# A change to a kernel

A Trainium2 kernel in raw Bass. Each change is traced through the code before it is run; then its result is given, and at the end why.

## The inputs

From the reference program:

~~~python
D_MODEL = 1024
BATCH = 1
SEQ = 512
DEPTH = 1
PLE_DIM = 256
HEAD_DIM = 64
D_CONF = 3 * D_MODEL // 8
D_SHORT = 3 * D_MODEL // 8
D_POOL = D_MODEL - D_CONF - D_SHORT
D_IN = 2 * D_CONF + 3 * D_SHORT + D_POOL
IN_SPLITS = tuple(int(v) for v in np.cumsum([D_CONF, D_CONF, D_SHORT, D_SHORT, D_SHORT]))
CONF_KERNEL = 31
SHORT_KERNEL = 3
POOL_WINDOWS = (2, 4, 8, 16)
N_POOL_GROUPS = len(POOL_WINDOWS)
POOL_GROUP = D_POOL // N_POOL_GROUPS
N_EXPERTS = 32
TOP_K = 4
D_EXPERT = D_MODEL
SWIGLU_LIMIT = 7.0
SWIGLU_ALPHA = 1.702
MOE_BLOCK = 128
LN_EPS = 1e-5
DEEPNORM_ALPHA = float((2 * DEPTH) ** 0.25)
DEEPNORM_BETA = float((8 * DEPTH) ** -0.25)
ATTN_WIDTH = D_MODEL // 2
ATTN_HEADS = 8
ATTN_HEAD_DIM = ATTN_WIDTH // ATTN_HEADS
DILATED_PAIRS = ((128, 1), (512, 4), (2048, 16))
ATTN_BLOCK = 128
ROPE_THETA = 10000.0
HGRN_WIDTH = D_MODEL - ATTN_WIDTH
HGRN_EXPAND = 128
HGRN_HEADS = HGRN_WIDTH // HGRN_EXPAND
HGRN_CHUNK = 16
NORM_EPS = 1e-6
def setup_inputs(seed=0):
    out = dict(first_inputs(seed))
    for name, value in second_inputs(seed + 1).items():
        if name != "x":
            out[name + "_2"] = value
    return out
def setup_inputs(seed=0):
    import zlib
    import numpy as np
    out = dict(_drawn_inputs(seed))
    spreads = {}
    factors = {'conv_a_b': 2.698,
     'ln_a_b': 3.908,
     'router_b': 2.71,
     'b_gate_up': 7.932,
     'b_down': 5.238,
     'norm1_w_2': 4.296,
     'hgrn_norm_w_2': 6.846,
     'norm2_w_2': 13.47,
     'final_norm_w_2': 7.444}
    for name, (base, spread) in spreads.items():
        noise = np.random.default_rng([zlib.crc32(name.encode()), seed]).standard_normal(out[name].shape)
        drawn = base * np.exp(spread * noise) if base else spread * noise
        out[name] = __import__('jax').numpy.asarray(drawn.astype(out[name].dtype))
    for name, factor in factors.items():
        out[name] = (out[name] * factor).astype(out[name].dtype)
    return out
~~~

## The kernel

This version passes the check below. Parts that the changes do not touch are left out, as marked.

~~~python
from contextlib import ExitStack
import numpy as np
import concourse.bass as bass
from concourse import mybir
ALU = mybir.AluOpType
ACT = mybir.ActivationFunctionType
AX = mybir.AxisListType
F32 = mybir.dt.float32
F32R = mybir.dt.float32r
I32 = mybir.dt.int32
U32 = mybir.dt.uint32
P = 128
S = 512
D = 1024
KT = D // P
TT = S // P
# ... lines 17 to 31 left out
BLOCKS = (S * TOPK + E * (CAP - 1)) // CAP
TABLE = BLOCKS + 4
LEAST_BLOCKS = -(-S * TOPK // CAP)
MAX_PER_EXPERT = -(-S // CAP)
META = 64
NB_META = 57
META_T = META - 1
META_LAST = META - 2
CHUNKS = 2
ROUNDS = 3
GU_PIECES = 8
PIECES = 12
# ... lines 44 to 49 stand in the diff
HEADS = 8
DH = 64
SCALE = DH ** -0.5
HG_HEADS = 4
LEVELS = 9
AHEAD = 4
TILE_LEVELS = 7
VT_STEPS = [3 * KT, 3 * KT + 4, 4 * KT] + [4 * KT + (3 * n + 1) // 2 for n in range(1, 22)] + [8 * KT] * 9
VT_ORDER = [(g, k) for g in range(4) for k in range(KT)] \
    + [(g, k) for half in range(2) for g in (4, 5) for k in range(4 * half, 4 * half + 4)] \
    + [(g, k) for g in (6, 7) for k in range(KT)]
VT_DONE = [next(u for u in range(HEADS * TT) if VT_STEPS[u + 1] > VT_ORDER.index((g, KT - 1))) for g in range(3, 8)]
# ... lines 62 to 66 left out
CH = 4096
HW = CH // 2
# ... lines 69 to 76 left out
AT_ROW = [q * S - P * (q * (q - 1) // 2) for q in range(TT + 1)]
AT_HEAD = AT_ROW[TT]
FFN_HALVES = FFN_T + FFN_T // 2
FRAW = 3
FPAIRS = 3
# ... lines 82 to 101 left out
def build(nc, a):
    ctx = ExitStack()
    with ctx:
        def sb(name, shape, dt=F32):
            return ctx.enter_context(nc.sbuf_tensor(name, shape, dt))
        def sem(name):
            return ctx.enter_context(nc.semaphore(name))
        parts = [CH, CH, CH, CH, 2 * CH]
        with ExitStack() as alias:
            ring_r = [alias.enter_context(nc.sbuf_tensor(f"ring_r{n}", [P, w], F32R)) for n, w in enumerate(parts)]
# ... lines 112 to 114 left out
        room = sb("room", [P, 24576])
# ... lines 116 to 126 left out
        bank = [ctx.enter_context(nc.psum_tensor(f"bank{i}", [P, 512], F32)) for i in range(8)]
        def v(at, n):
            return room[:, at:at + n]
        def vr(at, n):
            return room_r[:, at:at + n]
        def ring_at(at, n, of=None):
            q = min(at // CH, 4)
            return (ring if of is None else of)[q][:, at - q * CH:at - q * CH + n]
        def slot(n):
            return ring_at(n * CH, CH)
# ... lines 137 to 141 left out
        before = cst[:, 2 * P:3 * P]
        xT = v(0, KT * S).rearrange("p (k t) -> p k t", k=KT)
        x_hi = ring_at(5 * CH, KT * S, ring_r).rearrange("p (k t) -> p k t", k=KT)
        x_lo = ring_at(4 * CH, KT * S, ring_r).rearrange("p (k t) -> p k t", k=KT)
        zw_raw = [None, slot(1), slot(3), slot(0), ring_at(CH, KT * P)]
        zw_lo = [None, ring_at(CH, CH, ring_r), ring_at(3 * CH, CH, ring_r), ring_at(0, CH, ring_r), ring_at(CH, KT * P, ring_r)]
        zw_hi = [None, ring_at(2 * CH, CH, ring_r), vr(20480, CH), vr(0, CH), ring_at(CH + KT * P, KT * P, ring_r)]
# ... lines 149 to 154 left out
        invcnt = v(17036, 2 * S).rearrange("p (i t) -> p i t", i=2)
        pwin = v(18060, 2 * PP).rearrange("p (i t) -> p i t", i=2)
        mu_a = v(19116, S)
        rs_a = v(19628, S)
        AV, AG, CG, BV, BG, PL = [0, 2, 4], [1, 3, 5], [6, 8, 10], [7, 9, 11], [14, 15, 16], [12, 13]
        mixT = [z[:, j, :] for j in AV + BG + PL]
        SPLIT = [0, 1, 2, 6, 7]
        mixT_hi = {k: vr(n * S, S) for n, k in enumerate(SPLIT)}
        mixT_lo = {k: vr(4096 + (AV + BG + PL)[k] * S, S) for k in SPLIT}
        WO_ROWS = [slice(6 * 512, 8 * 512), slice(0, 3 * 512)]
        wo_raw = [slot(2), slot(3)]
        wo_hi = [ring_at(n * CH, CH, ring_r) for n in range(2)]
        wo_lo = [ring_at(n * CH, CH, ring_r) for n in (2, 3)]
# ... lines 168 to 173 stand in the diff
        bdn = v(11264, D)
        GT = v(9216, S)
        oh = v(9728, TT * TOPK * E).rearrange("p (i k e) -> p i k e", i=TT, k=TOPK)
        ohw = v(10240, TT * TOPK * E).rearrange("p (i k e) -> p i k e", i=TT, k=TOPK)
        mask = v(10752, TT * E).rearrange("p (i e) -> p i e", i=TT)
        gmat = v(10880, TT * E).rearrange("p (i e) -> p i e", i=TT)
        pos = v(11008, TT * E).rearrange("p (i e) -> p i e", i=TT)
        logit = v(11136, TT * E).rearrange("p (i e) -> p i e", i=TT)
        cmp_be = v(4096, NB_META * E)
        plet = v(6656, S)
        lgT = v(6016, S)
        braw = v(20480, 4 * 512)
        bias_tab = vr(12288, 4 * 512)
        sel_cur = vr(7680, P)
        spare_cols = vr(0, 4 * KT * P).rearrange("p (k s) -> p k s", k=4 * KT)[:, :, CAP:P]
        sel_all = v(7808, NB_META)
        xg = v(4096, D)
        xT_hi = vr(0, KT * P).rearrange("p (k s) -> p k s", k=KT)
        xT_lo = vr(1024, KT * P).rearrange("p (k s) -> p k s", k=KT)
# ... lines 193 to 195 left out
        actT_hi = vr(2048, KT * P).rearrange("p (k s) -> p k s", k=KT)
        actT_lo = vr(3072, KT * P).rearrange("p (k s) -> p k s", k=KT)
        y_sb = v(8192, D)
        raw_w = [ring_at(n * HW, HW) for n in range(PIECES)]
        w_lo = [ring_at(n * HW, HW, ring_r) for n in range(PIECES)]
        w_hi = [vr(at, HW) for at in (20480, 22528, 14336, 9216)]
# ... lines 202 to 221 left out
        uT_hi = vr(0, KT * S).rearrange("p (k t) -> p k t", k=KT)
        uT_lo = [ring_at(4 * CH + HG_HEADS * AT_HEAD + n * S, S, ring_r) for n in range(6)] \
            + [ring_at(3 * CH + n * S, S, ring_r) for n in (0, 7)]
# ... lines 225 to 235 left out
        AT = ring_at(4 * CH, HG_HEADS * AT_HEAD)
        c2 = slot(3)
# ... lines 238 to 244 left out
        mixed_lo = [rowvec_r[:, k * S:(k + 1) * S] for k in range(4)] + [vr(k * S, S) for k in range(HG_HEADS)]
        mixed_hi = [vr(15616, S), ring_at(3 * CH + 7 * S, S, ring_r), None, None] + [vr(8192 + k * S, S) for k in range(HG_HEADS)]
        hg_lo, hg_hi = (vr(at, HG_HEADS * S).rearrange("p (h t) -> p h t", h=HG_HEADS) for at in (0, 8192))
        wo_rows = [slice(0, 2 * S), slice(4 * S, 8 * S)]
        wo2_raw = [slot(2), slot(1)]
        wo2_lo = [ring_at(n * CH, CH, ring_r) for n in (2, 1)]
        wo2_hi = [[vr(2048 + n * 1024, 2 * S), vr(4096 + n * 2048, 4 * S)] for n in range(2)]
# ... lines 252 to 258 left out
        un2 = ring_at(4 * CH, CH).rearrange("p (i d) -> p i d", i=TT)
        u2T_hi = vr(0, KT * S).rearrange("p (k t) -> p k t", k=KT)
        u2T_lo = vr(20480, KT * S).rearrange("p (k t) -> p k t", k=KT)
        p_hi = [ring_at(n * CH, HW, ring_r) for n in range(RING2)]
        p_raw = [ring_at(n * CH + HW, HW) for n in range(RING2)]
        p_lo = [ring_at(n * CH + HW, HW, ring_r) for n in range(RING2)]
        fraw_w = [ring_at(n * HW, HW) for n in (0, 1, 6)]
        fpair = [ring_at(n * CH, CH, ring_r) for n in (5, 1, 2)]
        f_hi = [q[:, 0:HW] for q in fpair]
        f_lo = [q[:, HW:CH] for q in fpair]
        kt_hi, kt_lo = (ring_at(at, 4 * S, ring_r).rearrange("p (k t) -> p k t", k=4) for at in (4 * CH, 4 * CH + HW))
# ... lines 270 to 275 left out
        names = """xT_in consts_in xtok_in start_in ln_rows_in late_in table_zeroed h_out scattered y_out z_ready z_evac
            pads_ready conv_ready sq_ready mean_ready var_ready std_ready ln_a_ready sgl_ready pool_in_ready
            pool_ready short_ready zhi_done zlo_done lgT_ready pool_out_ready mixT_ready mix_ready mix_evac v1_ready s1_ready hn_ready hT_done_a
            hT_done_v hnT_ready h_ready router_ready mask_ready pos_ready e_ready ex_ready meta_ready dest_ready
            gm_ready gT_ready GT_ready pleg_ready plep_ready ple_parts ple_evac bdn_ready bdn_done idx_in sum_begun
# ... lines 281 to 290 left out
        raw_in = [sem(f"raw_in{n}") for n in range(PIECES)]
# ... lines 292 to 297 left out
        def chunk_cols(n):
            return {4: KT * P, 9: 2 * D}.get(n, CH)
        def chunk(eng, n):
            q = PRE_SLOT[n]
            eng.wait_ge(chunk_in[q], 16 * PRE_SLOT[0:n + 1].count(q))
            return slot(q)
        def after(b, s):
            return b * PIECES + (s + 1)
# ... lines 306 to 310 left out
        def at_cols(h, q, t, n):
            if t == q * P:
                at = (h * TT + q) * P
            else:
                at = HG_HEADS * S + h * (AT_HEAD - S) + AT_ROW[q] - q * P + t - (q + 1) * P
            return AT[:, at:at + n]
# ... lines 317 to 319 left out
        def out_rows(eng, n):
            q = 2 - n
            eng.wait_ge(chunk_in[q], 16 * (PRE_SLOT.count(q) + len(range(q, HALVES, RING2)) + 1))
            return slot(q).rearrange("p (k c) -> p k c", k=KT)
# ... lines 324 to 331 left out
        def _(sp):
            x_rows = a["xT"].rearrange("p (k t) -> p k t", k=KT)
            sp.dma_start(xT[:, 0:2, :], x_rows[:, 0:2, :]).then_inc(s["start_in"], 16)
            sp.dma_start(slot(0)[:, 0:CH // 4], a["wd"][0, :, 0:CH // 4]).then_inc(s["start_in"], 16)
            sp.dma_start(xT[:, 2:KT, :], x_rows[:, 2:KT, :]).then_inc(s["xT_in"], 16)
            sp.dma_start(slot(0)[:, CH // 4:CH // 2], a["wd"][0, :, CH // 4:CH // 2]).then_inc(s["xT_in"], 16)
            sp.dma_start(slot(0)[:, CH // 2:CH], a["wd"][0, :, CH // 2:CH]).then_inc(chunk_in[0], 16)
            for n in range(1, PRE):
                if n == 2:
                    sp.wait_ge(s["consts_in"], 16 * 9)
                if n in pre_used:
                    sp.wait_ge(s[pre_used[n][0]], pre_used[n][1])
                sp.dma_start(slot(PRE_SLOT[n])[:, 0:chunk_cols(n)], a["wd"][n, :, 0:chunk_cols(n)])\
                  .then_inc(chunk_in[PRE_SLOT[n]], 16)
            sp.wait_ge(s["meta_ready"], 3)
            T = sp.value_load(meta[0:1, META_T:META_T + 1], min_val=LEAST_BLOCKS, max_val=BLOCKS)
# ... lines 348 to 360 stand in the diff
            sp.wait_ge(s["h_ready"], 2 * TT)
            sp.dma_start(rowvec[:, 0:D], a["rows"][2:3, :].broadcast_to([P, D])).then_inc(s["ln_rows_in"], 16)
            sp.dma_start(rowvec[:, D:2 * D], a["rows"][3:4, :].broadcast_to([P, D])).then_inc(s["ln_rows_in"], 16)
            def more_loads(b):
                with sp.If(b[0] < T):
                    block_loads(b[0], False)
                    if b[1:]:
                        more_loads(b[1:])
            with sp.Fori(1, BLOCKS, ROUNDS) as b:
                more_loads([b + q for q in range(ROUNDS)])
            for n in range(HALVES):
                if n < RING2:
                    sp.wait_ge(s["used"], last * PIECES + (PLACE[2 * n + 1] + 1))
# ... lines 374 to 380 left out
                if n == 2:
                    sp.wait_ge(s["used"], last * PIECES + (PLACE[7] + 1))
# ... lines 383 to 385 left out
            for n in range(2):
                sp.wait_ge(s["vt_ready"], 4 + 4 * n)
                sp.dma_start(slot(2 - n), a["wo"][n]).then_inc(chunk_in[2 - n], 16)
            for f in range(FFN_HALVES):
                if f == 0:
                    sp.wait_ge(s["vt_ready"], 8)
                elif f == 2:
                    sp.wait_ge(s["sc_done"], HEADS * TT)
                    sp.wait_ge(s["oT_ready"], TT)
                elif f >= FRAW:
# ... lines 396 to 403 left out
            for n in range(2):
                part = slice(n * 512, (n + 1) * 512)
                sp.wait_ge(s["out_ready"], TT + n)
                sp.dma_start(a["out"][(TT - 1) * P:TT * P, part], outt[:, TT - 1, part]).then_inc(s["out_written"], 16)
            sp.wait_ge(s["out_written"], 16 * (TT + 1))
        @block.gpsimd
        def _(pool):
# ... lines 411 to 463 left out
            def block_pool(b, first):
# ... lines 465 to 467 left out
                if not first:
# ... lines 469 to 474 left out
            for i in range(TT):
                if i == TT - 1:
                    pool.wait_ge(s["pleg_ready"], 2 * TT)
# ... lines 478 to 491 left out
        def _(act):
# ... lines 493 to 502 left out
            def z_hi(c):
                chunk(act, c)
                act.activation(zw_hi[c], zw_raw[c], ACT.Copy).then_inc(s["zhi_done"], 1)
            act.wait_ge(s["xT_in"], 32)
            act.activation(x_hi[:, 0:KT // 2, :], xT[:, 0:KT // 2, :], ACT.Copy).then_inc(s["zhi_done"], 1)
            act.activation(x_hi[:, KT // 2:KT, :], xT[:, KT // 2:KT, :], ACT.Copy).then_inc(s["zhi_done"], 1)
            z_hi(1)
            for j in range(17):
# ... lines 511 to 514 left out
                act.activation(dst, bank[j % 4][:, :], ACT.Sigmoid if j in AG else ACT.Copy).then_inc(s["z_evac"], 1)
# ... lines 516 to 521 left out
            for rows in WO_ROWS:
                for n in range(2):
                    chunk(act, 5 + n)
                    act.activation(wo_hi[n][:, rows], wo_raw[n][:, rows], ACT.Copy).then_inc(s["zhi_done"], 1)
            def mix_hi(k):
                act.activation(mixT_hi[k], mixT[k], ACT.Copy).then_inc(s["zhi_done"], 1)
# ... lines 528 to 532 left out
            for i in range(2):
                act.wait_ge(s["pool_out_ready"], i + 1)
                act.activation(z[:, PL[i], :], bank[6 + i][:, :], ACT.Copy, scale=pcol("pool_scale", i))\
# ... lines 536 to 544 left out
                mix_hi(i)
            for i in range(TT):
                act.wait_ge(s["v1_ready"], i + 1)
                act.activation(rstd[:, i:i + 1], mva[:, i, 1:2], ACT.Sqrt, bias=eps_ln).then_inc(s["s1_ready"], 1)
            act.wait_ge(s["mix_ready"], 2 * TT)
            act.dma_start(pT, a["pT"].rearrange("p (k t) -> p k t", k=2)).then_inc(s["late_in"], 16)
            act.dma_start(bdn[0:E, :], a["bdn"]).then_inc(s["late_in"], 16)
            for k in range(0, KT, 2):
                act.wait_ge(s["hnT_ready"], k + 1)
                act.activation(hT[:, k, :], bank[k][:, :], ACT.Identity, bias=pcol("ln1_b", k), scale=pcol("ln1_g", k))\
                   .then_inc(s["hT_done_a"], 1)
            act.wait_ge(s["router_ready"], 1)
# ... lines 557 to 562 stand in the diff
                    act.wait_ge(s["used"], after(end, PIECES + s_ - 4))
                elif not first or s_ >= 8:
                    act.wait_ge(s["used"], after(b, s_ - 4))
                elif s_ == 0:
                    act.wait_ge(s["bias_split"], 1)
                elif s_ == 1:
                    act.wait_ge(s["ple_evac"], 2 * TT)
                elif s_ in (4, 5):
                    act.wait_ge(s["used"], s_ - 3)
                elif s_ == 6:
                    act.wait_ge(s["plep_ready"], 2 * TT)
                elif s_ == 7:
                    act.wait_ge(s["bdn_ready"], 2 * TT)
                act.activation(w_hi[s_ % PAIRS], raw_w[ORDER[s_]], ACT.Copy)\
                   .then_inc(s["hi_done"], counted(first or end is not None, s_))
            def ple_gate(g):
                act.wait_ge(s["pleg_ready"], g + 1)
# ... lines 580 to 583 left out
                act.activation(pproj[g % 4], bank[3 + g % 2][:, :], ACT.Copy).then_inc(s["ple_parts"], 1)
            act.wait_ge(s["h_ready"], 2 * TT)
            act.wait_ge(s["hnT_ready"], KT)
            def gathered_hi(b):
                act.wait_ge(s["xt_ready"], b + 1)
                for q in range(2):
                    ins = act.activation(xT_hi[:, 4 * q:4 * q + 4, 0:CAP],
                                         xt_bank(b, q)[:, 0:4 * CAP].rearrange("p (k s) -> p k s", k=4), ACT.Copy)
                ins.then_inc(s["x_hi"], 1)
            for g in range(2 * TT):
                if g == 2 * TT - 1:
                    act.wait_ge(s["pleg_ready"], 2 * TT)
# ... lines 596 to 599 left out
                if g == 2:
                    act.wait_ge(s["gT_ready"], 1)
                    act.activation(GT[0:E, :], bank[6][0:E, :], ACT.Copy).then_inc(s["GT_ready"], 1)
                if g == 1:
                    act.wait_ge(s["bias_one"], 1)
                    act.activation(bias_tab, braw, ACT.Copy).then_inc(s["bias_hi"], 1)
# ... lines 606 to 612 left out
            def turned_hi(b, c):
                act.wait_ge(s["turned"], b * CHUNKS + (c + 1))
                act.activation(actT_hi[:, 4 * c:4 * c + 4, 0:CAP],
                               bank[4 + c][:, 0:4 * CAP].rearrange("p (k s) -> p k s", k=4), ACT.Copy)\
                   .then_inc(s["act_hi"], 1)
            def outputs(b):
                act.wait_ge(s["used"], after(b + 1, 3))
                act.wait_ge(s["idx_kept"], b * 2 + 2)
                for n in range(2):
                    act.activation(y_sb[0:CAP, n * 512:(n + 1) * 512], bank[6 + n][0:CAP, :], ACT.Copy,
                                   scale=gate_cur[0:CAP, :]).then_inc(s["y_copied"], 1)
            def first_chunk(b, first=False):
                sigmoids(b, 0)
                split_hi(b, 9, first)
                split_hi(b, 10, first)
                turned_hi(b, 0)
                split_hi(b, 11, first)
# ... lines 630 to 633 left out
            def half_hi(h):
                half_in(act, h)
                act.activation(p_hi[h % RING2], p_raw[h % RING2], ACT.Copy).then_inc(s["fhi_done"], 1)
# ... lines 637 to 675 left out
            def normed(i):
                act.wait_ge(s["x2_ready"], X2_ROOT[i])
                act.activation(un[:, i, :], h2[:, i, :], ACT.Copy, scale=rstd[:, 4 + i:5 + i]).then_inc(s["un_ready"], 1)
# ... lines 679 to 688 left out
            for k in range(KT):
                act.wait_ge(s["unT_ready"], k + 1)
                act.activation(uT_hi[:, k, :], bank[k][:, :], ACT.Copy, scale=pcol("norm1", k)).then_inc(s["uT_done_a"], 1)
# ... lines 692 to 694 left out
            for j in range(20):
# ... lines 696 to 698 left out
                elif j < 8:
                    act.activation(hF[:, (j - 4) * S:(j - 3) * S], bank[j % 2][:, :], ACT.Sigmoid).then_inc(s["hsig_ready"], 1)
                elif j < 12:
                    act.activation(hG[:, j - 8, :], bank[j % 2][:, :], ACT.Sigmoid).then_inc(s["hsig_ready"], 1)
                else:
# ... lines 704 to 706 left out
                    act.activation(raw[:, m % 2, :], bank[j % 2][:, :], ACT.Copy).then_inc(s["p_evac"], 1)
# ... lines 708 to 713 left out
            def vt_out(g):
# ... lines 715 to 717 left out
                act.activation(v_tok[:, g, :] if g < 4 else i_tok[:, g - 4, :], bank[6 + g % 2][:, :], ACT.Copy)\
                   .then_inc(s["vt_evac"], 1)
            def probs_out(u):
# ... lines 721 to 724 left out
                act.activation(pTa[i], bank[2 + u % 2][:, 0:(i + 1) * P], ACT.Copy).then_inc(s["pt_evac"], 1)
            def head_out(h):
                act.wait_ge(s["pv_ready"], TT * (h + 1))
                lo = (h % 2) * DH
                act.activation(mix_att[lo:lo + DH, h // 2, :], bank[5][lo:lo + DH, :], ACT.Copy)\
                   .then_inc(s["pv_evac"], 1)
            def hgrn_evac(j):
# ... lines 732 to 734 left out
                act.activation(on[:, j, :], bank[6 + j % 2][:, :], ACT.Copy)
# ... lines 736 to 746 left out
            def wo_part_hi(q, n):
                out_rows(act, n)
                act.activation(wo2_hi[n][q], wo2_raw[n][:, wo_rows[q]], ACT.Copy).then_inc(s["fhi_done"], 1)
            def head_pair_hi(k):
                act.wait_ge(s["pv_evac"], 2 * k + 2)
                act.activation(mixed_hi[k], mixed[k], ACT.Copy).then_inc(s["fhi_done"], 1)
# ... lines 753 to 758 left out
            for u in range(HEADS * TT):
                h, i = divmod(u, TT)
# ... lines 761 to 775 left out
                elif u in WO_AT[2:4]:
# ... lines 777 to 784 left out
            for j in range(TT):
                act.wait_ge(s["hmix_ready"], j + 1)
                act.activation(hg_hi[:, :, j * P:(j + 1) * P], mix_hg[:, :, j * P:(j + 1) * P], ACT.Copy).then_inc(s["fhi_done"], 1)
            def ffn_hi(f):
# ... lines 789 to 791 left out
                elif f >= 1:
                    act.wait_ge(s["o2_ready"], 2 * TT)
                act.activation(f_hi[f % FPAIRS], fraw_w[f % FRAW], ACT.Copy).then_inc(s["fhi_done"], 1)
            def tile_hi(k):
# ... lines 796 to 798 left out
                act.activation(kt_hi[:, k % 4, :], fact[:, k, :], ACT.Copy).then_inc(s["kt_hi"], 1)
# ... lines 800 to 806 left out
            for k in range(KT):
                act.wait_ge(s["unT_ready"], KT + k + 1)
                act.activation(u2T_hi[:, k, :], bank[k][:, :], ACT.Copy, scale=pcol("norm2", k)).then_inc(s["u2T_hi"], 1)
# ... lines 810 to 840 left out
        def _(pe):
            def accumulate(out, pairs):
                n = len(pairs)
                for k, (lhsT, rhs) in enumerate(pairs):
                    ins = pe.matmul(out, lhsT, rhs, start=(k == 0), stop=(k == n - 1))
                return ins
            def product(out, x_hi, x_lo, w_hi, w_lo, start, stop):
                pe.matmul(out, x_hi, w_hi, start=start, stop=False, skip_group_check=True)
                pe.matmul(out, x_hi, w_lo, start=False, stop=False, skip_group_check=True)
                return pe.matmul(out, x_lo, w_hi, start=False, stop=stop, skip_group_check=True)
            pe.wait_ge(s["start_in"], 32)
            w0 = slot(0).rearrange("p (q k c) -> p q k c", q=2, k=KT)
# ... lines 853 to 862 left out
            chunk(pe, 0)
            for j in range(2, 4):
                first_tile(j, range(KT)).then_inc(s["z_ready"], 1)
            def z_tile(j):
                c = j // 4
                pe.wait_ge(s["zlo_done"], 2 + c)
                pe.wait_ge(s["z_evac"], j - 3)
                hi, lo = (w[c].rearrange("p (k c) -> p k c", k=KT) for w in (zw_hi, zw_lo))
                at = (j % 4) * P
                for k in range(KT):
                    ins = product(bank[j % 4][:, :], hi[:, k, at:at + P], lo[:, k, at:at + P], x_hi[:, k, :], x_lo[:, k, :],
                                  k == 0, k == KT - 1)
                ins.then_inc(s["z_ready"], 1)
            def mix(g, tiles):
                i, n = divmod(g, 2)
                w = chunk(pe, 5 + n).rearrange("p (k c) -> p k c", k=KT)
# ... lines 879 to 886 left out
            accumulate(bank[4][:, :], [(ones, z[:, t, :]) for t in AV]).then_inc(s["asum_ready"], 1)
# ... lines 888 to 893 left out
            accumulate(bank[5][:, :], [(ones, z[:, t, :]) for t in AG]).then_inc(s["var_ready"], 1)
            mix(4, range(NC_T, 2 * NC_T))
            for i in range(2):
                pe.wait_ge(s["pool_in_ready"], i + 1)
                accumulate(bank[6 + i][:, :], [(poolw[:, i, :], z[:, PL[i], :])]).then_inc(s["pool_out_ready"], 1)
            pe.wait_ge(s["std_ready"], 1)
            mix(5, range(NC_T, 2 * NC_T))
            def mix_split(g, tiles):
                i, n = divmod(g, 2)
                hi, lo = (w[n].rearrange("p (k c) -> p k c", k=KT) for w in (wo_hi, wo_lo))
                for k in tiles:
                    ins = product(bank[g][:, :], mixT_hi[k][:, i * P:(i + 1) * P], mixT_lo[k][:, i * P:(i + 1) * P],
                                  hi[:, k, :], lo[:, k, :], False, k == NC_T - 1)
# ... lines 907 to 910 left out
            pe.wait_ge(s["zlo_done"], 10)
            for g in range(2 * TT):
                mix_split(g, range(2 * NC_T, KT))
            pe.wait_ge(s["zlo_done"], 15)
            for g in range(2 * TT):
                mix_split(g, range(NC_T)).then_inc(s["mix_ready"], 1)
            pe.wait_ge(s["mix_evac"], 2 * TT)
            for i in range(TT):
                pe.wait_ge(s["hn_ready"], i + 1)
                for k in range(KT):
                    ins = pe.transpose(bank[k][:, i * P:(i + 1) * P], hn[:, i, k * P:(k + 1) * P], ident)
                    if i == TT - 1:
                        ins.then_inc(s["hnT_ready"], 1)
            pe.wait_ge(s["hT_done_a"], KT // 2)
# ... lines 925 to 931 stand in the diff
                accumulate(bank[3 + g % 2][:, :],
# ... lines 933 to 944 stand in the diff
            pe.wait_ge(s["late_in"], 32)
            ple_proj(0)
            pe.wait_ge(s["lgT_ready"], 1)
            for i in range(TT):
                ins = pe.transpose(bank[7][:, i * E:(i + 1) * E], lgT[0:E, i * P:(i + 1) * P], ident[0:E, 0:E])
            ins.then_inc(s["router_ready"], 1)
            ple_gate(0)
            pe.wait_ge(s["mask_ready"], 1)
            for i in range(TT):
                accumulate(bank[5][:, i * E:(i + 1) * E],
                           [(ones, mask[:, j, :]) for j in range(i)] + [(before, mask[:, i, :])])
            accumulate(bank[5][:, TT * E:(TT + 1) * E], [(ones, mask[:, j, :]) for j in range(TT)])\
                .then_inc(s["pos_ready"], 1)
# ... lines 958 to 968 left out
            def bias_down(g):
                i, n = divmod(g, 2)
# ... lines 971 to 976 left out
                accumulate(bdn_bank(g)[:, :], [(GT[0:E, i * P:(i + 1) * P], bdn[0:E, n * 512:(n + 1) * 512])])\
# ... lines 978 to 1006 left out
            def gate_up(b, s_, first=False):
                i = ORDER[s_]
                c, at = divmod(i, 4)
                pe.wait_ge(s["lo_done"], after(b, s_))
                hi, lo = (w.rearrange("p (k h n) -> p k h n", k=2, h=2) for w in (w_hi[s_ % PAIRS], w_lo[i]))
                for q in range(2):
                    k = 2 * at + q
                    for h in range(2):
                        ins = product(bank[2 * c + h][:, :], xT_hi[:, k, :], xT_lo[:, k, :],
                                      hi[:, q, h, :], lo[:, q, h, :], False, k == KT - 1)
                        if k == KT - 1 and h == 0:
                            ins.then_inc(s["gate_done"], 1)
                ins.then_inc(s["used"], counted(first, s_))
            def down(b, s_, edge=False):
# ... lines 1021 to 1023 left out
                hi, lo = (w.rearrange("p (r c) -> p r c", r=2) for w in (w_hi[s_ % PAIRS], w_lo[i]))
                for r in range(2):
                    k = 2 * d + r
                    for n in range(2):
                        ins = product(bank[6 + n][:, :], actT_hi[:, k, :], actT_lo[:, k, :],
                                      hi[:, r, n * 512:(n + 1) * 512], lo[:, r, n * 512:(n + 1) * 512],
# ... lines 1030 to 1035 left out
            def block_pe(b, first):
# ... lines 1037 to 1039 left out
                gate_up(b, 0, first)
                gate_up(b, 1, first)
                if not first:
# ... lines 1043 to 1045 left out
                if first:
# ... lines 1047 to 1055 left out
                if not first:
# ... lines 1057 to 1101 left out
            def p_tile(j):
                pe.wait_ge(s["flo_done"], j // 2 + 1)
                hi, lo = (w[j // 2 % RING2].rearrange("p (k c) -> p k c", k=KT) for w in (p_hi, p_lo))
                if 2 <= j < 6:
                    pe.wait_ge(s["p_evac_v"], j - 1)
                elif 6 <= j < 10:
                    pe.wait_ge(s["hsig_ready"], j - 1)
                elif 10 <= j < 14:
                    pe.wait_ge(s["p_evac_v"], j - 5)
                elif j >= 14:
                    pe.wait_ge(s["p_evac"], j - 13)
                c = (j % 2) * P
                for k in range(KT):
                    if j == 0:
                        pe.wait_ge(s["uT_done_v"], k + 1)
                    ins = product(bank[j % 2][:, :], hi[:, k, c:c + P], lo[:, k, c:c + P], uT_hi[:, k, :], uT_lo[k],
                                  k == 0, k == KT - 1)
                ins.then_inc(s["p_ready"], 1)
            def level(n):
# ... lines 1121 to 1125 left out
                for h in range(HG_HEADS):
                    q0 = h * S
                    if n <= TILE_LEVELS:
                        for j in range(TT):
                            at = q0 + j * P
                            ins = pe.matmul(bank[2 + h][:, j * P:(j + 1) * P], hK[:, at:at + P], hQ[:, at:at + P],
                                            start=True, stop=True)
                    elif n == TILE_LEVELS + 1:
                        for j in range(2):
                            at = q0 + 2 * j * P
                            ins = pe.matmul(bank[2 + h][:, j * P:(j + 1) * P], hK[:, at:at + P],
                                            hQ[:, at + P:at + 2 * P], start=True, stop=True)
# ... lines 1138 to 1149 left out
            def vt_step(n):
# ... lines 1151 to 1153 left out
                hi, lo = (w[h % RING2].rearrange("p (k c) -> p k c", k=4)[:, k % 4, :] for w in (p_hi, p_lo))
# ... lines 1155 to 1157 left out
                ins = product(bank[6 + g % 2][:, :], uT_hi[:, k, i * P:(i + 1) * P], uT_lo[k][:, i * P:(i + 1) * P], hi, lo,
# ... lines 1159 to 1178 left out
            def scores(u):
                h, i = divmod(u, TT)
                lo = (h % 2) * DH
# ... lines 1182 to 1184 left out
                pe.matmul(bank[u % 2][:, 0:(i + 1) * P], qkT[lo:lo + DH, m, i * P:(i + 1) * P],
                          qkT[lo:lo + DH, 4 + m, 0:(i + 1) * P], start=True, stop=True).then_inc(s["sc_ready"], 1)
            def probs_T(u):
                h, i = divmod(u, TT)
# ... lines 1189 to 1194 left out
            def values(u):
                h, i = divmod(u, TT)
                lo = (h % 2) * DH
# ... lines 1198 to 1200 left out
                for j in range(i + 1):
                    ins = pe.matmul(bank[5][lo:lo + DH, i * P:(i + 1) * P], v_tok[:, j, h * DH:(h + 1) * DH],
                                    pTa[i][:, j * P:(j + 1) * P], start=(j == 0), stop=(j == i), skip_group_check=True)
                ins.then_inc(s["pv_ready"], 1)
            def w_out(g, first, last):
                i, n = divmod(g, 2)
                w = out_rows(pe, n)
                for k in range(first, last):
                    at = slice(i * P, (i + 1) * P)
                    if k in OUT_HI:
                        q, r = (0, k) if k < 4 else (1, k - 4)
                        pe.wait_ge(s["flo_done"], HALVES + (4 if k < 4 else WO_PARTS))
                        ins = product(bank[g][:, :], mixed_hi[k][:, at], mixed_lo[k][:, at], wo2_hi[n][q][:, r * S:(r + 1) * S],
                                      wo2_lo[n][:, k * S:(k + 1) * S], k == 0, k == KT - 1)
                    else:
                        ins = pe.matmul(bank[g][:, :], mixed[k][:, at], w[:, k, :], start=False, stop=False, skip_group_check=True)
# ... lines 1217 to 1262 left out
            for f in range(FFN_T):
# ... lines 1264 to 1266 left out
                hi, lo = (w[f % FPAIRS].rearrange("p (k c) -> p k c", k=KT) for w in (f_hi, f_lo))
                for n in range(2):
                    for k in range(KT):
                        if f == 0 and n == 0:
                            pe.wait_ge(s["u2T_lo"], k + 1)
                        ins = product(bank[2 * (f % 2) + n][:, :], hi[:, k, n * P:(n + 1) * P], lo[:, k, n * P:(n + 1) * P],
# ... lines 1273 to 1275 left out
            def ffn_down(c, i, n):
                f = FFN_T + c
                hi, lo = (w[f % FPAIRS].rearrange("p (r c) -> p r c", r=2) for w in (f_hi, f_lo))
                for r in range(2):
                    k = 2 * c + r
                    ins = product(bank[2 * i + n][:, :], kt_hi[:, k % 4, i * P:(i + 1) * P],
                                  kt_lo[:, k % 4, i * P:(i + 1) * P], hi[:, r, n * 512:(n + 1) * 512],
                                  lo[:, r, n * 512:(n + 1) * 512], k == 0, k == FFN_T - 1)
# ... lines 1284 to 1305 left out
        def _(dve):
            step = Steps(dve, s["dve_steps"])
            def z_lo(c):
                dve.wait_ge(s["zhi_done"], 2 + c)
                dve.tensor_tensor(zw_lo[c], zw_raw[c], zw_hi[c].bitcast(F32), ALU.subtract).then_inc(s["zlo_done"], 1)
            for q in range(2):
                half = slice(q * KT // 2, (q + 1) * KT // 2)
                dve.wait_ge(s["zhi_done"], q + 1)
                dve.tensor_tensor(x_lo[:, half, :], xT[:, half, :], x_hi[:, half, :].bitcast(F32), ALU.subtract)\
                   .then_inc(s["zlo_done"], 1)
            z_lo(1)
            def shifted_sum(out, buf, lo, shift, hi=P):
                return dve.tensor_tensor(out[lo:hi], buf[lo:hi, POOL_PAD:PP], buf[lo:hi, POOL_PAD - shift:PP - shift],
# ... lines 1319 to 1356 left out
            for i in range(NC_T):
                dve.tensor_tensor(z[:, AV[i], :], z[:, AV[i], :], mu_a, ALU.subtract).then_inc(s["mean_ready"], 1)
            for i in range(2):
# ... lines 1360 to 1369 left out
                dve.tensor_tensor(dst, dst, src[:, POOL_PAD:PP], ALU.subtract).then_inc(s["pool_in_ready"], 1)
            def wo_low(rows, n, ready):
                dve.wait_ge(s["zhi_done"], ready)
                dve.tensor_tensor(wo_lo[n][:, rows], wo_raw[n][:, rows], wo_hi[n][:, rows].bitcast(F32), ALU.subtract)\
                   .then_inc(s["zlo_done"], 1)
            def mix_lo(k, ready):
                dve.wait_ge(s["zhi_done"], ready)
                dve.tensor_tensor(mixT_lo[k], mixT[k], mixT_hi[k].bitcast(F32), ALU.subtract).then_inc(s["zlo_done"], 1)
# ... lines 1378 to 1400 left out
            for i in range(TT):
                for n in range(2):
                    g = 2 * i + n
                    dve.wait_ge(s["mix_ready"], g + 1)
                    part = hn[:, i, n * 512:(n + 1) * 512]
                    dve.scalar_tensor_tensor(part, part, ALPHA, bank[g][:, :], ALU.mult, ALU.add)\
# ... lines 1407 to 1411 left out
                dve.tensor_scalar(hn[:, i, :], hn[:, i, :], mva[:, i, 0:1], rstd[:, i:i + 1], ALU.subtract, ALU.mult)\
                   .then_inc(s["hn_ready"], 1)
            for k in range(1, KT, 2):
                dve.wait_ge(s["hnT_ready"], k + 1)
                dve.tensor_scalar(hT[:, k, :], bank[k][:, :], pcol("ln1_g", k), pcol("ln1_b", k), ALU.mult, ALU.add)\
                   .then_inc(s["hT_done_v"], 1)
# ... lines 1418 to 1427 left out
            dve.tensor_tensor(gate[:, :, :], mv8[:, :, 0:TOPK], mv8[:, :, 0:1].broadcast_to([P, TT, TOPK]), ALU.subtract)\
# ... lines 1429 to 1445 left out
            step(dve.tensor_tensor(first_slot, end, nblk, ALU.subtract))
# ... lines 1447 to 1455 left out
            step(dve.tensor_scalar(whole, whole, 12582912.0, None, ALU.subtract))
            step(dve.tensor_scalar(whole, whole, float(1 - CAP * TABLE), None, ALU.mult))
            step(dve.scalar_tensor_tensor(destf[:, :], destf[:, :], float(TABLE), whole, ALU.mult, ALU.add))
            dve.tensor_copy(dest[:, :], destf[:, :]).then_inc(s["dest_ready"], 1)
            be = cmp_be.rearrange("p (b e) -> p b e", e=E)
            step(dve.tensor_tensor(be, end.unsqueeze(1).broadcast_to([P, NB_META, E]),
                                   blockid[:, 0:NB_META].unsqueeze(2).broadcast_to([P, NB_META, E]), ALU.is_le))
            step(dve.tensor_reduce(metaf[:, 0:NB_META], be, AX.X, ALU.add))
            step(dve.tensor_scalar(metaf[:, 0:NB_META], metaf[:, 0:NB_META], float(E - 1), None, ALU.min))
            step(dve.tensor_scalar(sel_all, metaf[:, 0:NB_META], pcol("expert"), None, ALU.is_equal))
            dve.tensor_copy(meta[0:1, 0:NB_META], metaf[0:1, 0:NB_META]).then_inc(s["meta_ready"], 1)
            step(dve.tensor_scalar(metaf[0:1, META_LAST:META_LAST + 1], end[0:1, E - 1:E], -1.0, None, ALU.add))
# ... lines 1468 to 1473 stand in the diff
            def split_lo(b, s_, edge=False):
                i = ORDER[s_]
                dve.wait_ge(s["hi_done"], after(b, s_))
                dve.tensor_tensor(w_lo[i], raw_w[i], w_hi[s_ % PAIRS].bitcast(F32), ALU.subtract)\
                   .then_inc(s["lo_done"], counted(edge, s_))
            dve.wait_ge(s["h_out"], 16 * TT)
            def gathered_lo(b):
                dve.wait_ge(s["x_hi"], b + 1)
                for q in range(2):
                    ins = dve.tensor_tensor(xT_lo[:, 4 * q:4 * q + 4, 0:CAP],
                                            xt_bank(b, q)[:, 0:4 * CAP].rearrange("p (k s) -> p k s", k=4),
# ... lines 1485 to 1491 stand in the diff
                dve.wait_ge(s["ple_evac"], g + 1)
                dve.wait_ge(s["h_ready"], 2 * i + 2)
                step(dve.scalar_tensor_tensor(part, part, ALPHA, plet, ALU.mult, ALU.add))
            def biased(g):
                part = acc[:, g // 2, g % 2 * 512:(g % 2 + 1) * 512]
                dve.wait_ge(s["bdn_ready"], g + 1)
                dve.tensor_tensor(part, part, bdn_bank(g)[:, :], ALU.add).then_inc(s["bdn_done"], 1)
            for g in range(4):
                gated(g)
            for g in range(4, 2 * TT):
                if g == 2 * TT - 1:
                    gathered_lo(0)
# ... lines 1504 to 1511 left out
            def turned_lo(b, c):
                dve.wait_ge(s["act_hi"], b * CHUNKS + (c + 1))
                dve.tensor_tensor(actT_lo[:, 4 * c:4 * c + 4, 0:CAP],
                                  bank[4 + c][:, 0:4 * CAP].rearrange("p (k s) -> p k s", k=4),
                                  actT_hi[:, 4 * c:4 * c + 4, 0:CAP].bitcast(F32), ALU.subtract)\
# ... lines 1517 to 1526 left out
            def first_chunk(b, first=False):
                activations(b, 0)
                split_lo(b, 9, first)
                split_lo(b, 10, first)
                turned_lo(b, 0)
                split_lo(b, 11, first)
# ... lines 1533 to 1561 left out
            def combine(i):
# ... lines 1563 to 1570 left out
                for q in range(2):
                    part = slice(q * 512, (q + 1) * 512)
                    ins = dve.scalar_tensor_tensor(acc[:, i, part], bank[2 * i + q][:, :], mva[:, i, 0:1], rowvec[:, part],
                                                   ALU.subtract, ALU.mult)
# ... lines 1575 to 1588 left out
            def half_lo(h):
                dve.wait_ge(s["fhi_done"], h + 1)
                dve.tensor_tensor(p_lo[h % RING2], p_raw[h % RING2], p_hi[h % RING2].bitcast(F32), ALU.subtract)\
# ... lines 1592 to 1611 left out
            for k in range(KT):
                dve.wait_ge(s["uT_done_a"], k + 1)
                dve.scalar_tensor_tensor(uT_lo[k], bank[k][:, :], pcol("norm1", k), uT_hi[:, k, :].bitcast(F32),
                                         ALU.mult, ALU.subtract).then_inc(s["uT_done_v"], 1)
# ... lines 1616 to 1620 left out
            step(dve.tensor_tensor(e0, l0, top, ALU.subtract))
            dve.tensor_tensor(e1, l1, top, ALU.subtract).then_inc(s["lb_ready"], 1)
# ... lines 1623 to 1627 left out
            for j in range(4):
                part = hQ[:, j * S:(j + 1) * S]
                dve.wait_ge(s["hsig_ready"], j + 1)
                dve.tensor_tensor(part, part, bank[j % 2][:, :], ALU.mult).then_inc(s["p_evac_v"], 1)
# ... lines 1632 to 1634 left out
            for j in range(4):
                part = hF[:, j * S:(j + 1) * S]
                dve.wait_ge(s["hsig_ready"], 5 + j)
                step(dve.tensor_scalar(part, part, lb1[:, j:j + 1], lb[:, j:j + 1], ALU.mult, ALU.add))
                ins = dve.tensor_scalar(hK[:, j * S:(j + 1) * S], part, -1.0, 1.0, ALU.mult, ALU.add)
# ... lines 1640 to 1651 left out
            for n in range(LEVELS + 1):
# ... lines 1653 to 1657 left out
                elif n < LEVELS:
# ... lines 1659 to 1670 left out
                for h in range(HG_HEADS):
# ... lines 1672 to 1676 left out
                    elif n == TILE_LEVELS + 1:
# ... lines 1678 to 1707 left out
            def wo_part_lo(q, n, part):
                dve.wait_ge(s["fhi_done"], HALVES + part)
                dve.tensor_tensor(wo2_lo[n][:, wo_rows[q]], wo2_raw[n][:, wo_rows[q]], wo2_hi[n][q].bitcast(F32), ALU.subtract)\
                   .then_inc(s["flo_done"], 1)
            def head_pair_lo(k, part):
                dve.wait_ge(s["fhi_done"], HALVES + part)
                dve.tensor_tensor(mixed_lo[k], mixed[k], mixed_hi[k].bitcast(F32), ALU.subtract).then_inc(s["flo_done"], 1)
# ... lines 1715 to 1719 left out
            for u in range(HEADS * TT):
# ... lines 1721 to 1728 left out
                elif u - 1 in WO_AT[2:4]:
# ... lines 1730 to 1732 left out
            for q in range(2):
                part = on[:, 2 * q:2 * q + 2, :].rearrange("p j (h c) -> p (j h) c", h=HG_HEADS)
                dve.tensor_tensor(part, part, hms[:, 8 * q:8 * q + 8].unsqueeze(2).broadcast_to([P, 8, P]), ALU.mult)\
# ... lines 1736 to 1738 left out
            def hmix_lo(j):
                part = slice(j * P, (j + 1) * P)
                dve.wait_ge(s["fhi_done"], HALVES + 7 + j)
                dve.tensor_tensor(hg_lo[:, :, part], mix_hg[:, :, part], hg_hi[:, :, part].bitcast(F32), ALU.subtract)\
# ... lines 1743 to 1750 left out
            def ffn_lo(f):
                dve.wait_ge(s["fhi_done"], HALVES + WO_PARTS + f + 1)
                dve.tensor_tensor(f_lo[f % FPAIRS], fraw_w[f % FRAW], f_hi[f % FPAIRS].bitcast(F32), ALU.subtract)\
                   .then_inc(s["flo_done"], 1)
            def tile_lo(k):
                dve.wait_ge(s["kt_hi"], k + 1)
                dve.tensor_tensor(kt_lo[:, k % 4, :], fact[:, k, :], kt_hi[:, k % 4, :].bitcast(F32), ALU.subtract)\
                   .then_inc(s["kt_lo"], 1)
            ffn_lo(0)
            for i in range(TT):
                for n in range(2):
                    g = 2 * i + n
                    dve.wait_ge(s["o2_ready"], g + 1)
                    part = h2[:, i, n * 512:(n + 1) * 512]
                    dve.tensor_tensor(part, part, bank[g][:, :], ALU.add).then_inc(s["h3_ready"], 1)
# ... lines 1766 to 1768 left out
            for k in range(KT):
                dve.wait_ge(s["u2T_hi"], k + 1)
                dve.scalar_tensor_tensor(u2T_lo[:, k, :], bank[k][:, :], pcol("norm2", k), u2T_hi[:, k, :].bitcast(F32),
                                         ALU.mult, ALU.subtract).then_inc(s["u2T_lo"], 1)
# ... lines 1773 to 1788 left out
            def added(i, n):
                part = h2[:, i, n * 512:(n + 1) * 512]
                dve.tensor_tensor(part, part, bank[2 * i + n][:, :], ALU.add).then_inc(s["h3_ready"], 1)
            def scaled(i, part):
                dve.scalar_tensor_tensor(outt[:, i, part], h2[:, i, part], rstd[:, 4 + i:5 + i], rowvec[:, part], ALU.mult, ALU.mult)\
                   .then_inc(s["out_ready"], 1)
            for i in range(TT - 1):
# ... lines 1796 to 1800 left out
                scaled(i, slice(0, D))
# ... lines 1802 to 1810 left out
            for n in range(2):
                scaled(i, slice(n * 512, (n + 1) * 512))
# ... lines 1813 to 1844 left out
def kernel(**inputs):
# ... lines 1846 to 1854 left out
    def pack(chunks):
        out = np.zeros((len(chunks), P, CH), np.float32)
# ... lines 1857 to 1870 left out
    gu = gu.transpose(0, 5, 1, 3, 2, 4, 6).reshape(E, GU_PIECES, P, HW)
    dn = x["w_down"][0].reshape(E, 4, 2, P, D).transpose(0, 1, 3, 2, 4).reshape(E, 4, P, HW)
# ... lines 1873 to 1877 left out
    arrays["wp"] = np.stack([cols(w2, [a + q, a + q + 1]) for a in (12, 16, 24, 0, 4) for q in (0, 2)]
                            + [w[:, q * HW:(q + 1) * HW] for w in vi for q in range(2)])
# ... lines 1880 to 1890 left out
    for g in range(4):
        lo = (g % 2) * 64
        poolw[g // 2, lo:lo + 64, lo:lo + 64] = x["pool_w"][0, g]
# ... lines 1894 to 1914 left out
~~~

## The check

Each version is built for the chip and then run in the instruction-level simulator with its race detector on. The run must end, and the outputs must be finite and agree with the reference within bounds. A version can fail by a data race, a semaphore race, a deadlock, NaN or inf, wrong values, a read of memory that it has not written, or a refusal by the build. The simulator fills memory that was never written with NaN and refuses most reads of bytes that still belong to an earlier tile. The race detector takes semaphore waits and drains, with what follows from them, as order. Queue order serves between TensorE's matmuls and transposes, except in the row-tile case below; on another engine it does not order a compute instruction's write after an earlier compute instruction's read, whatever the distance. It also counts as data races, when nothing orders them, two engines on one PSUM bank and 32-partition quadrant, reads included; two matmuls from different row tiles of one tiling mode into one bank and quadrant; and two Pool instructions in which different Q7 cores both read or both write the same 16 partitions, the cores being counted from each operand's start partition. A wait on an engine's compute instruction covers its earlier compute instructions. Most reads of SBUF or PSUM bytes last written under another tensor's name are refused, padding included.

## Change 1, to the kernel above

~~~diff
--- before.py
+++ after.py
@@ -44,6 +44,7 @@
 ORDER = [0, 1, 10, 11, 2, 3, 4, 5, 6, 7, 8, 9]
 PLACE = [ORDER.index(i) for i in range(PIECES)]
 PAIRS = 4
+FIRST_LOADS = [0, 10, 11, 1, 2, 3, 4, 5, 7, 8, 9, 6]
 X2_FIRST = [1, 3, 6, 8]
 X2_SECOND = [2, 5, 9, 10]
 X2_ROOT = [4, 7]
@@ -168,6 +169,11 @@
         hn = v(20480, TT * D).rearrange("p (i d) -> p i d", i=TT)
         acc = v(16384, TT * D).rearrange("p (i d) -> p i d", i=TT)
         hT = v(0, KT * S).rearrange("p (k t) -> p k t", k=KT)
+        hT_hi = ring_at(2 * CH, KT * S, ring_r).rearrange("p (k t) -> p k t", k=KT)
+        hT_lo = [ring_at(at + k * S, S, ring_r) for at in (HW, 3 * CH + HW) for k in range(KT // 2)]
+        pg_raw = slot(4)
+        pg_hi = ring_at(CH, CH, ring_r)
+        pg_lo = ring_at(4 * CH, CH, ring_r)
         pT = v(15360, 2 * S).rearrange("p (k t) -> p k t", k=2)
         sgate = [v(22528 + n * S, S) for n in range(4)]
         pproj = [v(14336, S), v(14848, S), v(8192, S), v(8704, S)]
@@ -348,13 +354,15 @@
             last = sp.value_load(meta[0:1, META_LAST:META_LAST + 1], min_val=LEAST_BLOCKS - 1, max_val=BLOCKS - 1)
             def block_loads(b, first):
                 expert = sp.value_load(meta[0:1, bass.ts(b, 1)], min_val=0, max_val=E - 1)
-                for i in range(PIECES):
+                for i in FIRST_LOADS if first else range(PIECES):
                     if not first:
                         sp.wait_ge(s["used"], after(b, PLACE[i]) if i >= 10 else after(b - 1, PLACE[i]))
+                    elif i == 10:
+                        sp.wait_ge(s["pleg_ready"], TT)
+                    elif i == 1:
+                        sp.wait_ge(s["pleg_ready"], 2 * TT)
                     elif i == 6:
                         sp.wait_ge(s["plep_ready"], 2 * TT)
-                    elif i == 8:
-                        sp.wait_ge(s["pleg_ready"], 2 * TT)
                     sp.dma_start(raw_w[i], a["wmoe"][bass.ts(expert, 1), i].rearrange("o p n -> (o p) n"))\
                       .then_inc(raw_in[i], 16)
             block_loads(0, True)
@@ -557,6 +565,13 @@
             act.activation(lgT[0:E, :], bank[0][0:E, :], ACT.Copy).then_inc(s["lgT_ready"], 1)
             act.wait_ge(s["e_ready"], 1)
             act.activation(gate[:, :, :], gate[:, :, :], ACT.Exp).then_inc(s["ex_ready"], 1)
+            act.wait_ge(s["hT_done_v"], KT // 2)
+            act.wait_ge(s["hT_done_a"], KT // 2)
+            for q in range(2):
+                part = slice(4 * q, 4 * q + 4)
+                act.activation(hT_hi[:, part, :], hT[:, part, :], ACT.Copy).then_inc(s["zhi_done"], 1)
+            chunk(act, 8)
+            act.activation(pg_hi, pg_raw, ACT.Copy).then_inc(s["zhi_done"], 1)
             def split_hi(b, s_, first=False, end=None):
                 landed(act, b, s_)
                 if end is not None:
@@ -925,7 +940,7 @@
             pe.wait_ge(s["hT_done_v"], KT // 2)
             accumulate(bank[0][0:E, :], [(rw[:, k, :], hT[:, k, :]) for k in range(KT)]).then_inc(s["router_ready"], 1)
             def ple_proj(g):
-                i, n = divmod(g, 2)
+                n, i = divmod(g, TT)
                 w = chunk(pe, 9)[:, 0:2 * D].rearrange("p (k c) -> p k c", k=2)
                 if g >= 2:
                     pe.wait_ge(s["ple_parts"], g - 1)
@@ -933,12 +948,21 @@
                            [(pT[:, k, i * P:(i + 1) * P], w[:, k, n * 512:(n + 1) * 512]) for k in range(2)])\
                     .then_inc(s["plep_ready"], 1)
             def ple_gate(g):
-                i, n = divmod(g, 2)
-                w = chunk(pe, 7 + n).rearrange("p (k c) -> p k c", k=KT)
+                n, i = divmod(g, TT)
+                at = slice(i * P, (i + 1) * P)
                 if g == 2 * TT - 1:
                     pe.wait_ge(s["ple_parts"], g - 1)
-                accumulate(bank[1 + g % 2][:, :], [(hT[:, k, i * P:(i + 1) * P], w[:, k, :]) for k in range(KT)])\
-                    .then_inc(s["pleg_ready"], 1)
+                if n == 0:
+                    w = chunk(pe, 7).rearrange("p (k c) -> p k c", k=KT)
+                    accumulate(bank[1 + g % 2][:, :], [(hT[:, k, at], w[:, k, :]) for k in range(KT)])\
+                        .then_inc(s["pleg_ready"], 1)
+                    return
+                hi, lo = (w.rearrange("p (k c) -> p k c", k=KT) for w in (pg_hi, pg_lo))
+                pe.wait_ge(s["zlo_done"], 18)
+                for k in range(KT):
+                    ins = product(bank[1 + g % 2][:, :], hT_hi[:, k, at], hT_lo[k][:, at], hi[:, k, :], lo[:, k, :],
+                                  k == 0, k == KT - 1)
+                ins.then_inc(s["pleg_ready"], 1)
             def ple(g):
                 ple_proj(g)
                 ple_gate(g)
@@ -1468,6 +1492,13 @@
             dve.tensor_copy(meta[0:1, META_LAST:META_LAST + 1], metaf[0:1, META_LAST:META_LAST + 1])\
                .then_inc(s["meta_ready"], 1)
             dve.tensor_copy(meta[0:1, META_T:META], end[0:1, E - 1:E]).then_inc(s["meta_ready"], 1)
+            for q in range(2):
+                part = slice(4 * q, 4 * q + 4)
+                dve.wait_ge(s["zhi_done"], 16 + q)
+                dve.tensor_tensor(ring_at((0, 3 * CH)[q] + HW, HW, ring_r).rearrange("p (k t) -> p k t", k=KT // 2), hT[:, part, :], hT_hi[:, part, :].bitcast(F32), ALU.subtract)\
+                   .then_inc(s["zlo_done"], 1)
+            dve.wait_ge(s["zhi_done"], 18)
+            dve.tensor_tensor(pg_lo, pg_raw, pg_hi.bitcast(F32), ALU.subtract).then_inc(s["zlo_done"], 1)
             dve.wait_ge(s["bias_hi"], 1)
             dve.tensor_tensor(bias_tab[E:2 * E, :], braw[E:2 * E, :], bias_tab[E:2 * E, :].bitcast(F32), ALU.subtract)\
                .then_inc(s["bias_split"], 1)
@@ -1485,7 +1516,7 @@
                                             xT_hi[:, 4 * q:4 * q + 4, 0:CAP].bitcast(F32), ALU.subtract)
                 ins.then_inc(s["x_lo"], 1)
             def gated(g):
-                i, n = divmod(g, 2)
+                n, i = divmod(g, TT)
                 part = acc[:, i, n * 512:(n + 1) * 512]
                 dve.wait_ge(s["ple_parts"], g + 1)
                 dve.tensor_tensor(plet, sgate[g % 4], pproj[g % 4], ALU.mult).then_inc(s["ple_evac"], 1)
~~~

### Trace

1. Hunks in order.
 - `FIRST_LOADS`: a new issue order for the first block's twelve pieces.
 - New views: `hT_hi` (ring slot 2), `hT_lo` (second halves of slots 0 and 3), `pg_raw`/`pg_lo` (slot 4), `pg_hi` (slot 1).
 - SP `block_loads`: waits on `pleg_ready` 4 and 8, and `plep_ready` 8, at other pieces.
 - ACT: two copies into `hT_hi` and one into `pg_hi`, three more increments of `zhi_done`.
 - PE: `ple_proj` and `ple_gate` go column half first; the second half uses three-term products, after `zlo_done` 18. Banks 1 to 4 as before.
 - DVE: three subtractions, three increments of `zlo_done`, placed before the `bias_hi` wait.
 - DVE `gated`: the same reordering of `i, n`.

2. Geometry. CH = 4096 and HW = 2048 floats. `hT_hi` is 8·512 = 4096 at 8192, filling slot 2. `hT_lo[0..3]` lie at 2048 to 4095, `hT_lo[4..7]` at 14336 to 16383. DVE writes `ring_at((0, 3 * CH)[q] + HW, HW, ring_r)` as four 512-column tiles, so q=0 gives tiles 0 to 3 and q=1 tiles 4 to 7. That agrees with the list's indexing, and no view crosses a ring part.

3. Which chunks sit in the ring? `PRE_SLOT` is not printed. The old waits free piece 6 (12288 to 14335) after `plep_ready` 8 and pieces 8 to 11 after `pleg_ready` 8. That fits chunk 9 (2·D = 2048 floats) in the first half of slot 3 and chunks 7 and 8 in slots 5 and 4. `pg_raw = slot(4)` with `chunk(act, 8)`, and releasing pieces 10 and 11 at `pleg_ready` 4, agree with it. `hT_lo` then misses chunk 9 exactly.

4. Do the new writers overwrite the mixing weights? `wo_hi` is in slots 0 and 1, `wo_lo` in 2 and 3. ACT's copies come after `act.wait_ge(s["mix_ready"], 2 * TT)`; DVE waited for `mix_ready` g+1 up to 8. The last `mix_split` of each g carries that increment, and the Trainium skill states for TensorE that matmuls complete in program order, so all weight reads precede it. Ordered.

5. Counts of `zhi_done`. Two for x, four for chunks 1 to 4, four for WO_ROWS, five for SPLIT: 15, which matches PE's final wait `zlo_done` 15. The new increments are 16 and 17 for `hT`, 18 for `pg`. DVE waits 16+q, giving 16 and 17, then 18. On the other side `zlo_done` reaches 16, 17, 18, and PE waits 18. Each semaphore is raised by one engine here, so no other increment can meet these thresholds.

6. Are all `hT` tiles written before they are read? Even tiles come from ACT, odd ones from DVE. ACT waits for both `hT_done_v` 4 and `hT_done_a` 4 before its first copy. DVE's subtraction waits for `zhi_done` 16, which follows those waits. Both sources are therefore ordered.

7. `pg_lo` overwrites `pg_raw` in place, at identical addresses and element size. ACT's read of `pg_raw` ends before `zhi_done` 18, DVE alone rewrites, and PE reads `pg_lo` only after `zlo_done` 18. PE no longer reads chunk 8 raw, since n==0 uses `chunk(pe, 7)`. The bytes were written under the ring name by DMA and read so; afterwards they are written and read under `ring_r`, as `zw_lo[1]` over `zw_raw[1]` is. All products take F32R on both operands, `hT_lo[k][:, at]` being 128 columns against a moving width of 512 into one bank. DVE reads SBUF inputs starting at partition 0. Operands are legal.

8. Block loads against the new readers. SP's order is 0, 10, 11, 1, 2, 3, 4, 5, 7, 8, 9, 6. Piece 0 covers 0 to 2047, outside `hT_lo`. Piece 10 waits for four gates, the last readers of chunk 7, and 11 follows behind the same wait. Piece 1 would overwrite `hT_lo`; it waits for `pleg_ready` 8, raised by the last product. Pieces 2 to 5 (slots 1, 2), 7 (`hT_lo`) and 8, 9 (slot 4) issue after that wait. Piece 6 still waits for `plep_ready` 8. DVE and ACT reads precede `zlo_done` 18, hence these gates.

9. Could delayed loads deadlock? Gate 4 needs `zlo_done` 18, which needs DVE past its `meta_ready` code and ACT past the `Exp`. ACT's new block waits only on `e_ready` before it, the two hT counts and chunk 8, loaded before SP's meta wait. DVE's new waits depend on ACT instructions that precede ACT's gate loop. DVE's later `bias_hi` wait is met at ACT's g == 1, needing only gates of the first half. `split_hi` for s_ = 0 needs piece 0, without a new wait; s_ = 1 already waited for `ple_evac` 8, so piece 1 arriving after `pleg_ready` 8 closes no cycle. s_ = 2 and later stand behind it. Where exactly PE calls `ple(g)` is left out, but gates 0 to 3 do not need the split. No cycle appears in the printed waits.

10. Bank reuse. Gate g uses bank 1+g%2 with the previous user g-2; for gates 2 to 6 `ple_proj(g)` waits for `ple_parts` g-1 before it, and gate 7 has the wait itself. Numbering is by g, so the new i, n mapping does not touch that.

11. Consumers of the mapping. g=0..3 is n=0, i=0..3; g=4..7 is n=1. PE proj, PE gate and DVE `gated` all use `divmod(g, TT)`. `gated(3)` now waits for `h_ready` 8 rather than 4. Is that circular? ACT has waited for `h_ready` 8 ahead of the gate loop, so any `ple_parts` increment already implies it.

12. `biased(g)` keeps `g // 2, g % 2`. Should it run before `gated` on the same part, ALPHA would scale the bias. Its calls are in lines left out. If lagged by four, `biased(1)` on part (0,1) at g=5 follows `gated(4)`, and `biased(3)` on (1,1) at g=7 follows `gated(5)` at least. If called as `biased(g)` straight after `gated(g)`, part (2,1) at g=5 would precede `gated(6)`. The printed lines do not decide; no fault can be rested on it.

13. Room bytes 0 to 4095: `xT_hi` and `spare_cols` overlay `hT`. Gates through g=7 used to read `hT`, so their writers had to follow `pleg_ready` 8; the printed pool and ACT code contain that wait. The new ACT and DVE reads finish before gate 4 and so fall inside it.

14. Weighing: counts, aliases, load order and mapping all close. The riskiest new access is `hT_lo`/`pg_hi` in ring bytes that piece loads reuse, closed by `sp.wait_ge(s["pleg_ready"], 2 * TT)` at piece 1. The residual doubt is the unprinted order of `biased`. The forecast is a pass.

Verdict before the run: it passes the check (chance of passing: 80 in 100).

### Result

The version passed the check. It also gave the right result on a Trainium2 chip.

## Why change 1 passed

A near version read memory that it had not written, or went out of bounds:

~~~text
RuntimeError: Attempt to read data for sbuf tensor room (id: 18) accessed memory that's potentially conflicting with
  - room_r (line 113, 
~~~

From that version to this one:

~~~diff
--- before.py
+++ after.py
@@ -45,5 +45,5 @@
 PLACE = [ORDER.index(i) for i in range(PIECES)]
 PAIRS = 4
-FIRST_LOADS = [0, 1, 7, 10, 11, 2, 3, 4, 5, 8, 9, 6]
+FIRST_LOADS = [0, 10, 11, 1, 2, 3, 4, 5, 7, 8, 9, 6]
 X2_FIRST = [1, 3, 6, 8]
 X2_SECOND = [2, 5, 9, 10]
@@ -171,5 +171,5 @@
         hT = v(0, KT * S).rearrange("p (k t) -> p k t", k=KT)
         hT_hi = ring_at(2 * CH, KT * S, ring_r).rearrange("p (k t) -> p k t", k=KT)
-        hT_lo = vr(0, KT * S).rearrange("p (k t) -> p k t", k=KT)
+        hT_lo = [ring_at(at + k * S, S, ring_r) for at in (HW, 3 * CH + HW) for k in range(KT // 2)]
         pg_raw = slot(4)
         pg_hi = ring_at(CH, CH, ring_r)
@@ -360,5 +360,5 @@
                     elif i == 10:
                         sp.wait_ge(s["pleg_ready"], TT)
-                    elif i == 2:
+                    elif i == 1:
                         sp.wait_ge(s["pleg_ready"], 2 * TT)
                     elif i == 6:
@@ -959,7 +959,7 @@
                     return
                 hi, lo = (w.rearrange("p (k c) -> p k c", k=KT) for w in (pg_hi, pg_lo))
-                pe.wait_ge(s["zlo_done"], 19)
+                pe.wait_ge(s["zlo_done"], 18)
                 for k in range(KT):
-                    ins = product(bank[1 + g % 2][:, :], hT_hi[:, k, at], hT_lo[:, k, at], hi[:, k, :], lo[:, k, :],
+                    ins = product(bank[1 + g % 2][:, :], hT_hi[:, k, at], hT_lo[k][:, at], hi[:, k, :], lo[:, k, :],
                                   k == 0, k == KT - 1)
                 ins.then_inc(s["pleg_ready"], 1)
@@ -1496,5 +1496,5 @@
                 part = slice(4 * q, 4 * q + 4)
                 dve.wait_ge(s["zhi_done"], 16 + q)
-                dve.tensor_tensor(hT_lo[:, part, :], hT[:, part, :], hT_hi[:, part, :].bitcast(F32), ALU.subtract)\
+                dve.tensor_tensor(ring_at((0, 3 * CH)[q] + HW, HW, ring_r).rearrange("p (k t) -> p k t", k=KT // 2), hT[:, part, :], hT_hi[:, part, :].bitcast(F32), ALU.subtract)\
                    .then_inc(s["zlo_done"], 1)
             dve.wait_ge(s["zhi_done"], 18)
~~~

The easiest place to break is the storage of the low half of `hT`. Gates 0 to 3 (`n == 0`) still multiply the raw `hT[:, k, at]`, while DVE forms the low part as soon as `zhi_done` reaches 16 and 17, with no printed wait on those gates. The version is safe because `hT_lo` lies in ring columns 2048–4095 and 14336–16383, not in the room.

In the near version `hT_lo = vr(0, KT * S)` covered exactly the bytes of `hT = v(0, KT * S)`. DVE rewrote them as `room_r`, and a later read as `room` was refused. The message names both tensors; the reader is likely one of gates 1 to 3, since PE runs gate 0 ahead of the matmul that raises `pos_ready`, on which DVE's block counts likely wait. The deciding rule is the stated check, confirmed by the message: most reads of bytes last written under another tensor's name are refused. On a chip those gates could have taken low parts in place of `hT`; not run.

The new place needs its own protection. Pieces 1 and 7 cover these columns, so `FIRST_LOADS` puts both behind `sp.wait_ge(s["pleg_ready"], 2 * TT)`, met only after the last product. The near version also waited for `zlo_done` 19, whereas the increments, counted from the printed definitions and waits, reach 18: a likely hang behind the first fault, not run.

The trace in hindsight. Steps 2 and 8 decided it: they place `hT_lo` in the ring and hold pieces 1 and 7 behind `pleg_ready` 8. Step 1 is wrong in one detail: the wait for `plep_ready` 8 stays at piece 6, as step 8 says. Step 13 says bytes 0 to 4095 where it means columns. What is missing is the explicit remark that gates 0 to 3 still read raw `hT` while DVE writes its low part; step 13 only covers later writers of those room columns. Step 3 inferred `PRE_SLOT`, and steps 9 and 12 rested on left-out calls of `ple` and `biased`. The pass settles those doubts for the simulator; the chip's right result is separate evidence.

To carry over. When only some products move to a high and low split of an operand, check that the low part does not overwrite raw bytes that the unsplit products still read, and that loads reusing its new place wait for the last split product.
